# A change to a kernel

A Trainium2 kernel in raw Bass. Each change is traced through the code before it is run; then its result is given, and at the end why.

## The inputs

From the reference program:

~~~python
D_MODEL = 1024
BATCH = 1
SEQ = 512
DEPTH = 2
HEAD_DIM = 64
D_MIX = D_MODEL
HA = (D_MIX // 2) // (2 * HEAD_DIM)
HB = (D_MIX // 4) // HEAD_DIM
HC = (D_MIX // 4) // HEAD_DIM
WA = HA * 2 * HEAD_DIM
WB = HB * HEAD_DIM
WC = HC * HEAD_DIM
ROT_DIM = HEAD_DIM // 4
ROPE_THETA = 500000.0
Q_BLOCK = 128
LN_EPS = 1e-5
SUBLN_EPS = 1e-5
DEEPNORM_ALPHA = (2 * DEPTH) ** 0.25
DEEPNORM_BETA = (8 * DEPTH) ** -0.25
SPLIT_SIZES = (WA, WA, WA, WA, WB, WB, WB, HB, WB, WC, WC, WC, WC)
VALUE_SEGMENTS = (2, 6, 11)
D_IN = sum(SPLIT_SIZES)
SPLIT_POINTS = tuple(int(v) for v in np.cumsum(SPLIT_SIZES)[:-1])
DEPTH_2 = 1
A_HEADS = 4
A_HEAD_DIM = 128
IDX_HEADS = 8
IDX_DIM = 64
TOPK_MAX = 256
B_HEADS = 4
B_KEY_DIM = 128
B_VAL_DIM = 128
B_CHUNK = 64
C_HEADS = 4
C_Q_RANK = 384
C_KV_RANK = 256
C_NOPE = 128
C_ROPE = 64
C_V = 128
ROPE_THETA_2 = 10000.0
REL_BUCKETS = 32
REL_MAX_DIST = 128
D_FF = -(-8 * D_MODEL // (3 * 256)) * 256
QBLOCK = 128
EPS = 1e-6
N_BRANCH = 3
def setup_inputs(seed=0):
    out = dict(first_inputs(seed))
    for name, value in second_inputs(seed + 1).items():
        if name != "x":
            out[name + "_2"] = value
    return out
def setup_inputs(seed=0):
    import zlib
    import numpy as np
    out = dict(_drawn_inputs(seed))
    spreads = {}
    factors = {'b_forget': 51.825,
     'lambda_q1': 4.075,
     'lambda_q2': 3.062,
     'lambda_k2': 4.246,
     'subln_g': 8.0,
     'mla_q_norm_2': 8.0,
     'mla_kv_norm_2': 8.0,
     'hgrn_out_norm_2': 8.0,
     'attn_norm_2': 4.074,
     'ffn_norm_2': 5.291}
    for name, (base, spread) in spreads.items():
        noise = np.random.default_rng([zlib.crc32(name.encode()), seed]).standard_normal(out[name].shape)
        drawn = base * np.exp(spread * noise) if base else spread * noise
        out[name] = __import__('jax').numpy.asarray(drawn.astype(out[name].dtype))
    for name, factor in factors.items():
        out[name] = (out[name] * factor).astype(out[name].dtype)
    return out
~~~

## The kernel

This version passes the check below. Parts that the changes do not touch are left out, as marked.

~~~python
import math
from contextlib import ExitStack
import numpy as np
import concourse.bass as bass
from concourse import mybir
F32 = mybir.dt.float32
F32R = mybir.dt.float32r
BF16 = mybir.dt.bfloat16
I32 = mybir.dt.int32
U8 = mybir.dt.uint8
ACT = mybir.ActivationFunctionType
ALU = mybir.AluOpType
AX = mybir.AxisListType.X
P = 128
S = 512
NT = S // P
D = 1024
KD = D // P
DEPTH = 2
HD = 64
# ... lines 21 to 62 left out
def constants():
# ... lines 64 to 73 left out
    rot = (r < 2 * half)[:, None]
# ... lines 75 to 124 left out
def split_two_pi():
    rest, parts = 2 * math.pi, []
    for bits in (8, 11):
        unit = 2.0 ** (math.floor(math.log2(rest)) - bits + 1)
# ... lines 129 to 134 left out
        self.sem, self.n = sem, 0
    def on(self, ins, k=1):
# ... lines 137 to 139 left out
def plan(only_block1=False):
    steps, groups, slabs, pieces, items, units = [], [], [], [], [], []
    def slab(name, K=KD, cols=P, wide=False, split=True, **kw):
        n = 4 if wide else 1
        i = len(slabs)
        slabs.append(dict(name=name, K=K, cols=cols, wide=wide, split=split, last=None, first=None, pieces=[], each=K // n,
                          **kw))
        for q in range(n):
# ... lines 148 to 154 left out
            pieces.append(dict(slab=i, q=q, size=PIECE if "gate" in kw else 4 * elements, n=elements, split=split, after=state["after"],
                               raw=at["raw"], high=at.get("high")))
        return i
    def group(kind, slab=None, **kw):
        g = len(groups)
        groups.append(dict(kind=kind, slab=slab, g=g, **kw))
        if slab is not None:
            used(slab, g)
            if state["mid"] and kw.get("K") == KD:
                steps.append(("half", g))
                groups[g]["cut"] = 6 if kw.get("src") == "y" else KD // 2
                state["mid"]()
        if not kw.get("late"):
            steps.append(("group", g))
        return g
# ... lines 170 to 180 left out
        for _ in range(min(n, len(state["rounds"]))):
# ... lines 182 to 193 left out
        for _ in range(2 if n < len(items) and items[n]["tile"] == NT - 1 else 1):
# ... lines 195 to 218 left out
        for it in its:
# ... lines 220 to 276 left out
    for l in range(DEPTH):
# ... lines 278 to 281 left out
        steps.append(("layer", l))
        raws = {}
        def rope_raw(h, i, l=l, raws=raws):
# ... lines 285 to 291 stand in the diff
        rope_raw(0, 0)
        rope_two(0)
        rope_turn(0, 1)
        jobs = []
# ... lines 296 to 302 left out
            group("T", hold["bv"], N=512, K=KD, tile=t, dst=("V", 512), layer=l)
        for t in range(NT):
            jobs.append((lambda t=t: vv(t), 1, 0))
# ... lines 306 to 322 stand in the diff
        for c in range(2):
            for i in range(2):
                jobs.append((lambda c=c, i=i: cqk(c, i), 1, 4 * (c + 3)))
# ... lines 326 to 342 left out
        for kind, base in (("B", 0), ("C", 2)):
            for c in range(2):
                units.append(dict(kind=kind, chunk=4 + base + c, layer=l))
                for e in range(2):
                    for t in range(NT):
                        its.append(dict(kind=kind, head=2 * c + e, tile=t, K=P * (t + 1), maps=1,
                                        unit=len(units) - 1, rows=(64 * e, 64),
# ... lines 350 to 369 left out
        wide_tiles(wo, (3,), dst=("resid", 0), src="y", layer=l)
# ... lines 371 to 426 left out
    return dict(y_ready=y_ready, steps=steps, groups=groups, slabs=slabs, pieces=pieces, items=items, units=units)
# ... lines 428 to 431 left out
        for ring in ("raw", "high"):
# ... lines 433 to 436 left out
    for k, (op, arg) in enumerate(steps):
# ... lines 438 to 445 left out
    behind, before, n = {}, -1, 0
# ... lines 447 to 459 left out
        before = k
# ... lines 461 to 465 left out
def second(steps, groups, slabs, items, units, state, slab, used, group, turn_rows, wide_tiles, weave, paced, flush, new_rings, rounds):
# ... lines 467 to 474 left out
    hold, rot = {}, {}
# ... lines 476 to 481 left out
    def kpe():
        rot["kpe"] = from_rest("mpe", 0, ("raw", 0))
    jobs = [(lambda: from_rest("ak2", 0, ("ak", 0)), 1, 0)]
    for c in range(4):
        jobs.append((lambda c=c: from_rest("saq", c, ("qk", c)), 1, 0))
    for c in range(3):
        jobs.append((lambda c=c: latents_q(c), 1, 0))
    for c in range(2):
        jobs.append((lambda c=c: from_rest("mkv", c, ("ckv", c)), 1, 0))
    jobs.append((kpe, 1, 0))
    its = [dict(kind="I", head=h, tile=t, K=P * (t + 1), maps=1, unit=None, after=0)
           for t in range(NT - 1, 0, -1) for h in range(IDX_HEADS)]
# ... lines 494 to 511 left out
    raws = [group("F", s_rope, c0=128 * c, K=3, src="cq", dst=("raw", c), scale=1.0) for c in range(2)]
# ... lines 513 to 588 left out
    for kind in "MX":
# ... lines 590 to 594 left out
    jobs = []
# ... lines 596 to 602 left out
        jobs.append((lambda h=h: next_f(h + 1), 0))
        level(0, 1)
        jobs.append((lambda h=h: next_q(h + 1), 0))
        level(1, 0)
        jobs.append((next_gate, 0))
        jobs.append((lambda h=h: gate_step(h + 1, ("hg_gate_d", 0)), 0))
        level(2, 1)
        jobs.append((lambda h=h: gate_step(h + 1, ("hg_gate_a", 1)), 0))
        level(3, 0)
        jobs.append((next_gate, 1))
        jobs.append((lambda h=h: gate_step(h + 1, ("hg_gate_d", 1)), 0))
        level(4, 0)
        jobs.append((lambda h=h: hgrn_gate(h), 1))
# ... lines 616 to 618 left out
        jobs.append((lambda h=h: hgrn_turn(h), 1))
        jobs.append((next_gate, 0))
        jobs.append((lambda h=h: hgrn_state(h), 1))
        if not last:
            jobs.append((next_gate, 0))
        jobs.append((lambda h=h: hgrn_out(h), 2 * last))
        if not last:
            jobs.append((next_gate, 0))
        jobs.append((lambda h=h: hgrn_meansq(h), int(last)))
        jobs.append((lambda h=h: hgrn_norm(h), 0))
# ... lines 629 to 662 left out
        begun.append(group(what, sl, K=KD, ring=0, late=True, cols=P * (NT - 1), **(dict(chunk=0, gate=begun[0]) if begun else {})))
# ... lines 664 to 671 left out
    for i in range(N_DOWN):
# ... lines 673 to 680 left out
        steps.append(("down", dict(i=i, slabs=two)))
    for t in range(NT):
        steps.append(("final", t))
def annotate(steps, groups, items, units):
    count, y_ready = {}, []
# ... lines 686 to 692 stand in the diff
    for i, u in enumerate(units):
        u["sem"] = u["kind"] if u["kind"] in "AC" else "other"
        u["nth"] = nth(u["sem"])
        if u["kind"] == "C":
            done[(u["layer"], u["chunk"])] = ("unit", i)
    for op, arg in steps:
        if op == "gate3" and not groups[arg]["first"]:
            order.append((groups[arg]["layer"], groups[arg]["chunk"]))
        if op == "fin" and units[arg]["kind"] == "C":
            u = units[arg]
# ... lines 703 to 705 left out
        if op in ("ln_in", "ln"):
            norms += 1
            seen[arg if op == "ln_in" else arg[1]] = norms
        elif op == "group":
            gr = groups[arg]
            kind, dst = gr["kind"], gr.get("dst") or ("", 0)
            if kind == "to_hT":
                if "norm" not in gr:
                    gr["after_ln"] = seen[gr["tile"]]
                hT_groups = (hT_groups + [arg])[-2:]
                tile_groups[gr["tile"]] = tile_groups.get(gr["tile"], [])[-1:] + [arg]
            gr["hT_group"], gr["hT_tile"] = list(hT_groups), list(tile_groups.get(gr.get("tile"), []))
# ... lines 718 to 724 stand in the diff
                slot[dst] = ("group", arg)
            if dst[0] in ("V", "av"):
# ... lines 727 to 740 stand in the diff
                else:
                    last_gate = ("gated", nth("gated"))
                    done[(gr["layer"], gr["chunk"])] = last_gate
                if gr["layer"] < DEPTH:
                    gr["unit"] = max(i for i, u in enumerate(units)
                                     if u["chunk"] == gr["chunk"] and u["layer"] == gr["layer"])
            if kind == "meansq":
                units[gr["unit"]]["meansq"] = arg
                gr["nth"] = units[gr["unit"]]["nth"]
            if kind in ("gate", "ffgate"):
                gr["min_nth"] = nth("min")
            if kind == "up":
                gr["before"] = ups.get(gr["chunk"])
# ... lines 754 to 758 left out
            if dst[0] == "resid2":
                resid2[gr["tile"]] = resid2.get(gr["tile"], []) + [arg]
            if "norm" in gr:
                turned_norm[gr["norm"]] = arg + 1
            if kind in ("up", "ffgate", "ffup", "hg_state", "hg_attn", "hg_turn", "hg_out"):
                gr["nth"] = nth(kind)
            if dst[0] in ("hf", "hq"):
                slot[dst[0]] = ("group", arg)
            if gr.get("src") in ("y", "ya", "yb", "oc", "mix"):
# ... lines 768 to 773 stand in the diff
            low = nth("x_low")
            if arg[0] == "y":
                y_ready.append(done[(nth(("y", arg[1])) - 1, arg[1])])
# ... lines 777 to 780 left out
        elif op == "norm":
            if arg["nth"] >= NT:
                arg["groups"] = resid2[arg["tile"]]
            if arg["nth"] >= 2:
                arg["turned"] = turned_norm[arg["nth"] - 2]
        elif op == "scores":
            it = items[arg]
            kind, h = it["kind"], it["head"]
            if kind in "ABC":
                names = [("qk", it["q"]), ("qk", it["k"])]
                vkey = ("V", 0 if it["v"][0] < 512 else 512)
            elif kind == "I":
                names, vkey = [("qk", 4 + h // 2), ("ik", 0)], None
            elif kind == "M":
                names, vkey = [("qn", h), ("kn", h), ("qp", h // 2), ("kpe", 0)], ("V", 0)
            else:
                names, vkey = [("qk", h), ("ak", 0)], ("av", 0)
            it["operands"] = [slot[n] for n in names]
# ... lines 799 to 805 stand in the diff
    steps, groups, slabs, pieces, items, units = (
        pl[k] for k in ("steps", "groups", "slabs", "pieces", "items", "units"))
    def passed(kinds):
        at, c = [], 0
        for it in items:
# ... lines 811 to 815 left out
    for it in items:
# ... lines 817 to 820 left out
    bank_no, nth_use, before, last_use = [], [], [], {}
# ... lines 822 to 827 left out
    def use(g):
        return nth_use[g]
    with ExitStack() as ctx:
        def sb(name, shape, dt=F32):
            return ctx.enter_context(nc.sbuf_tensor(name, shape, dt))
        def sem(name):
            return ctx.enter_context(nc.semaphore(name))
# ... lines 835 to 838 left out
        qk = sb("qk", [P, 8, S])
# ... lines 840 to 844 left out
        PR = sb("probs", [P, 3, S])
        PT = sb("probs_T", [P, 2, S])
        raw = sb("raw", [P, 2, S])
# ... lines 848 to 864 left out
        xh.update(hT=hT_high, y=hT_high)
# ... lines 866 to 876 left out
        RC = sb("rows_or_spread", [P, 4, S])
        rows = RC[:, :, :].rearrange("p (a b) c -> p a (b c)", a=2)
        ckb = RC
# ... lines 880 to 882 left out
        xl.update(y=yl, ya=yl[:, 0:4, :], yb=yl[:, 4:8, :], oc=over("oc_low", RC_at, [P, 4, S]),
                  mix=over("mix_low", V_at, [P, KD, S]))
# ... lines 885 to 900 left out
        cum, cum_min = z[0:4, 0:S], z[0:4, S:2 * S]
# ... lines 902 to 909 left out
        X = W[:, SHARED_AT // 4:SHARED_END // 4].rearrange("p (c n) -> p c n", n=S)
        cqT, ckvT, qp, kpe = PR, PT, X[:, 5:7, :], X[:, 7, :]
# ... lines 912 to 940 left out
        table_out = nc.dram_tensor("bias_table", (4, 2 * P), F32, kind="Internal").ap()
        table_back = bass.AP(table_out.tensor, 0, [[1, P], [2 * P, 4], [1, P]])
        acts = [x_[:, c, :] for x_, n in ((y, 8), (mix, 8), (acts_more, 6)) for c in range(n)]
# ... lines 944 to 949 stand in the diff
            return CN[:, c:c + n]
        def gate_x(i):
            return cn(("sin1", "cos1")[i % 2])
        gates = nc.dram_tensor("gates", (N_GATES, P, S), F32, kind="Internal").ap()
# ... lines 954 to 965 left out
        group_full = sem("group_full")
        evac = [sem(f"bank_read{i}") for i in range(PROJ_BANKS if only_block1 else BANKS)]
        prep, eps_set, ident_in = sem("prep_done"), sem("eps_set"), sem("ident_in")
        N_CONSTS_IN = 16 * (1 + 2 * DEPTH + (0 if only_block1 else 11))
# ... lines 970 to 975 stand in the diff
        o_free = {k: sem(f"unit_done_{k}") for k in ("A", "C", "other")}
        sq_done = sem("squares_done")
        lam_dot, lam_exp, lam_done = sem("lam_dot"), sem("lam_exp"), sem("lam_done")
        var_done, rstd_done, ln_done = sem("var_done"), sem("rstd_done"), sem("ln_done")
# ... lines 980 to 992 left out
        table_a, table_d = sem("rope_table_scalar"), sem("rope_table_vector")
# ... lines 994 to 1004 left out
        def unit_done(eng, u):
            eng.wait_ge(o_free[units[u]["sem"]], units[u]["nth"])
# ... lines 1007 to 1083 left out
        def consumed(eng, seq):
            if seq >= len(groups):
                eng.wait_ge(down_full, seq - len(groups) + 1)
            elif seq >= 0:
                eng.wait_ge(group_full, seq + 1)
        last_B = [max((n for n, it in enumerate(items) if it["kind"] == "B" and units[it["unit"]]["layer"] == l))
                  for l in range(DEPTH)]
        first_B = min(soft1_at[n] for n, it in enumerate(items) if it["kind"] == "B")
        last_C = max(n for n, it in enumerate(items) if it["kind"] == "C")
        last_M = max((n for n, it in enumerate(items) if it["kind"] == "M"), default=None)
# ... lines 1094 to 1100 stand in the diff
        table_group = next((gr["g"] for gr in groups if gr["kind"] == "bias_table"), None)
        arg_group = {gr["what"]: gr["g"] for gr in groups if gr["kind"] == "sumsq"}
        level_group = {(gr["head"], gr["level"]): gr["g"] for gr in groups if gr["kind"] == "hg_attn"}
# ... lines 1104 to 1106 left out
        hf_group = [gr["g"] for gr in groups if (gr.get("dst") or ("",))[0] == "hf"]
        hq_group = [gr["g"] for gr in groups if (gr.get("dst") or ("",))[0] == "hq"]
        puts = sorted(level_group.values())
        arg_prev_put = dict(zip(puts[1:], puts[:-1]))
        block = ctx.enter_context(nc.Block())
        @block.sync
        def _(sp):
# ... lines 1114 to 1116 left out
            def constants_in():
# ... lines 1118 to 1124 left out
                if not only_block1:
# ... lines 1126 to 1134 left out
                    for i, b in enumerate((0, REL_BUCKETS - 1)):
                        sp.dma_start(ends[:, i, :], a["rel_bias_2"][b].partition_broadcast(P)).then_inc(pos_in, 16)
            tile_in(0)
            for i, p in enumerate(pieces):
# ... lines 1139 to 1145 left out
                if p["after"][0] == "tail" and p["raw"] < SHARED_END and p["raw"] + p["size"] > SHARED_AT:
                    sp.wait_ge(group_full, last_hgrn + 1)
# ... lines 1148 to 1155 left out
            if only_block1:
                sp.wait_ge(ln_done, n_ln)
# ... lines 1158 to 1165 left out
        def _(pool):
            wait_group = group_waits(pool)
            def lambdas(l):
                if l:
                    pool.wait_ge(lam_done, 2 * l)
# ... lines 1171 to 1178 stand in the diff
                    lambdas(arg)
                elif op == "layer" and not only_block1:
                    pool.wait_ge(table_stored, 16)
                    pool.dma_start(circulant, table_back).then_inc(table_loaded, 16)
                elif op == "soft1" and arg in last_B:
                    l = last_B.index(arg)
                    pool.wait_ge(ln_done, NT * (l + 1))
                    pool.wait_ge(soft1_done, soft1_at[last_B[l]])
                    if l == DEPTH - 1 and not only_block1:
                        pool.wait_ge(rot_done, NT * 2 * DEPTH)
                        pool.dma_start(attn_row, a["attn_norm_2"][0].partition_broadcast(P)).then_inc(attn_row_in, 16)
                    pool.dma_start(rows[:, 0, :], a["ln_g"][l].partition_broadcast(P)).then_inc(rows_in, 16)
                    pool.dma_start(rows[:, 1, :], a["ln_b"][l].partition_broadcast(P)).then_inc(rows_in, 16)
                elif op == "angles":
                    pool.wait_ge(ln_done, n_ln)
                    pool.dma_start(onehot.bitcast(I32), a["positions_2"][0].partition_broadcast(P)).then_inc(keys_in, 16)
# ... lines 1195 to 1201 left out
                elif op == "group" and arg == last_up:
                    pool.wait_ge(group_full, last_up + 1)
                    pool.dma_start(rows[:, 0, :], a["ffn_norm_2"][0].partition_broadcast(P)).then_inc(rows_in, 16)
                    pool.dma_start(rows[:, 1, :], a["final_norm_2"].partition_broadcast(P)).then_inc(rows_in, 16)
# ... lines 1206 to 1208 left out
                elif op == "split":
                    p = pieces[arg]
                    pool.wait_ge(w_high, p["nth"])
                    nc.gpsimd.tensor_tensor(piece_view(WR, p, "raw"), piece_view(WF, p, "raw"),
                                            piece_view(WR, p, "high"), ALU.subtract).then_inc(w_low, 1)
        @block.tensor
        def _(pe):
# ... lines 1216 to 1223 left out
            def arrived(q):
                if q not in seen:
                    seen.add(q)
                    p = pieces[q]
                    if p["split"]:
                        pe.wait_ge(w_low, p["nth"])
                    else:
                        pe.wait_ge(p["loaded"], p["landed"])
            for op, arg in steps:
# ... lines 1233 to 1235 left out
                elif op in ("group", "half", "early"):
                    gr = groups[arg]
                    g, kind = arg, gr["kind"]
                    ps, _ = bank_of(g)
# ... lines 1240 to 1247 left out
                    if gr["slab"] is not None:
# ... lines 1249 to 1252 left out
                        elif src == "hT":
                            for gg in (gr["early_hT"] if op == "early" else gr["hT_tile"] if kind == "T" else gr["hT_group"]):
                                wait_group(gg)
# ... lines 1256 to 1266 left out
                        for k in range(begin, end):
# ... lines 1268 to 1270 left out
                            for j, (buf, ring, x_) in enumerate(terms):
                                w_ = weight_at(buf, gr["slab"], k, ring)
# ... lines 1273 to 1277 left out
                                else:
                                    c0 = gr.get("c0", 0)
                                    mm = nc.tensor.matmul(ps[:, on], w_[:, c0:c0 + P], x_[:, k, on],
                                                          start=first, stop=last)
                        if op == "group":
                            mm.then_inc(group_full, 1)
                    elif kind == "swap":
# ... lines 1285 to 1295 stand in the diff
                    elif kind == "bias_rows":
                        pe.wait_ge(bias_ready, 1)
                        pe.wait_ge(table_loaded, 16)
                        nc.tensor.matmul(ps[:, :], circulant[:, gr["head"], :], onehot_back,
                                         start=True, stop=True).then_inc(group_full, 1)
                    elif kind == "bias":
                        wait_group(gr["rows"])
                        t = gr["tile"]
# ... lines 1304 to 1309 stand in the diff
                        mm.then_inc(group_full, 1)
                    elif kind in ("meansq", "hg_meansq"):
                        if kind == "meansq":
                            pe.wait_ge(sq_done, gr["nth"])
                        else:
                            pe.wait_ge(hg_sq, gr["head"] + 1)
                        nc.tensor.matmul(ps[:, :], cn("ones"), tg[:, 1, :],
                                         start=True, stop=True).then_inc(group_full, 1)
                    elif kind == "sumsq":
                        pe.wait_ge(lat_sq, 1 if gr["what"] == "cq" else 2)
                        for k in range(gr["K"]):
                            mm = nc.tensor.matmul(ps[:, :], cn("ones"), flat[:, k + (0 if gr["what"] == "cq" else 3), :], start=(k == 0),
                                                  stop=(k == gr["K"] - 1))
                        mm.then_inc(group_full, 1)
                    elif kind == "to_hT":
# ... lines 1325 to 1328 left out
                        else:
                            pe.wait_ge(ln_done, gr["after_ln"])
# ... lines 1331 to 1333 left out
                            mm = nc.tensor.transpose(ps[:, j * P:(j + 1) * P], row[:, k * P:(k + 1) * P], cn("ident"))
                        mm.then_inc(group_full, 1)
                    elif kind == "hg_attn":
                        h, lv = gr["head"], gr["level"]
                        if lv < 0:
                            pe.wait_ge(hg_dve, 2 * (h + 1))
                            wait_group(gr["slots"]["hq"][1])
                            _, kk, qq = by_head[h % 2]
# ... lines 1342 to 1347 left out
                        mm.then_inc(group_full, 1)
                    elif kind == "hg_turn":
# ... lines 1350 to 1352 left out
                            mm = nc.tensor.transpose(ps[:, r], hA[:, r], cn("ident"))
                        mm.then_inc(group_full, 1)
                    elif kind == "hg_state":
                        wait_group(turn_group[gr["head"]])
                        for gg in (gr["vals"][(("V", 512), t)] for t in range(NT)):
                            wait_group(gg)
# ... lines 1359 to 1364 left out
                        mm.then_inc(group_full, 1)
                    elif kind == "hg_out":
                        for gg in gr["states"]:
                            wait_group(gg)
# ... lines 1369 to 1376 left out
                        mm.then_inc(group_full, 1)
                elif op == "scores":
                    it = items[arg]
                    t, K, kind = it["tile"], it["K"], it["kind"]
                    for what, idx in it["operands"]:
                        if what == "rot":
                            pe.wait_ge(rot_done, idx)
# ... lines 1384 to 1417 left out
                            mm = nc.tensor.matmul(ps[:, 0:K], qk[:, it["head"], tq], akT[:, 0:K], start=True, stop=True)
# ... lines 1419 to 1429 left out
                        mm = nc.tensor.transpose(T[:, j * P:(j + 1) * P], PR[:, i % 3, j * P:(j + 1) * P], cn("ident"))
                    mm.then_inc(turned, 1)
                elif op == "pv":
                    it = items[arg]
                    u, t, i = it["unit"], it["tile"], turned_at[arg] - 1
# ... lines 1435 to 1437 left out
                    for gg in it["values"]:
                        wait_group(gg)
# ... lines 1440 to 1466 left out
        def _(act):
# ... lines 1468 to 1470 left out
            def link(ins):
                act.wait_ge(act_step, step.on(ins))
# ... lines 1473 to 1480 left out
            act.dma_start(rows[0:1, 0, :], a["ln_in_g"].partition_broadcast(1)).then_inc(first_rows_in, 16)
            act.dma_start(rows[0:1, 1, :], a["ln_in_b"].partition_broadcast(1)).then_inc(first_rows_in, 16)
# ... lines 1483 to 1487 left out
            for op, arg in steps:
# ... lines 1489 to 1491 left out
                elif op == "group":
                    gr = groups[arg]
                    g, kind = arg, gr["kind"]
                    ps, read = bank_of(g)
                    dst = gr.get("dst") or ("", 0)
                    if kind in ("swap", "meansq", "hg_meansq", "sumsq", "hg_attn", "hg_state", "up", "ffup") \
                            or dst[0] in ("resid", "resid2"):
                        continue
                    act.wait_ge(group_full, g + 1)
                    if kind == "T" and dst[0] == "V":
                        nc.scalar.activation(V[:, gr["tile"], dst[1]:dst[1] + gr["N"]], ps[:, 0:gr["N"]],
                                             ACT.Copy).then_inc(read, 1)
                    elif kind == "T" and dst[0] == "av":
                        nc.scalar.activation(avv[:, gr["tile"], :], ps[:, 0:P], ACT.Copy)
                        nc.scalar.activation(iw[:, gr["tile"], :], ps[:, P:P + IDX_HEADS], ACT.Copy,
                                             scale=IDX_SCALE).then_inc(read, 1)
                    elif kind == "F" and dst[0] == "raw":
# ... lines 1509 to 1514 stand in the diff
                        if dst == ("kn", 0):
                            act.wait_ge(topk_done, NT - 1)
                        nc.scalar.activation(plain[dst[0]](dst[1]), ps[:, :], ACT.Copy, scale=gr["scale"])\
                            .then_inc(read, 1)
                    elif kind == "F" and dst[0] == "cumlog":
                        if gr["nth"] > 1:
                            act.wait_ge(cum_done, gr["nth"] - 1)
                        log1p_exp_abs(cum_l, ps[0:4, :], bias=bfc[0:4, gr["layer"]:gr["layer"] + 1]).then_inc(cum_ln, 1)
                    elif kind == "bias_table":
                        nc.scalar.activation(table_row, ps[0:4, 0:2 * P], ACT.Copy).then_inc(read, 1)
                    elif kind == "bias_rows":
                        nc.scalar.activation(shifted[:, :], ps[:, :], ACT.Copy).then_inc(read, 1)
# ... lines 1527 to 1534 stand in the diff
                    elif kind == "to_hT":
                        cols = slice(gr["tile"] * P, (gr["tile"] + 1) * P)
                        nc.scalar.activation(xh["hT"][:, 4 * gr["half"]:4 * gr["half"] + 4, cols],
                                             ps[:, :].rearrange("p (k t) -> p k t", k=4), ACT.Copy).then_inc(x_high, 1)
                    elif kind == "gate":
                        if gr["tg_rot"]:
                            act.wait_ge(rot_done, gr["tg_rot"])
# ... lines 1542 to 1556 left out
                    elif kind == "sigmoid":
                        i = gr["nth"]
                        if i == 0:
                            act.wait_ge(rot_done, n_swaps)
                        if i >= 2:
                            act.wait_ge(gates_out[i % 2], 16 * (i // 2))
                        nc.scalar.activation(gate_x(i), ps[:, :], ACT.Copy).then_inc(read, 1)
                    elif kind == "hg_turn":
                        nc.scalar.activation(hF, ps[:, :], ACT.Copy).then_inc(read, 1)
                    elif kind == "hg_out":
                        nc.scalar.activation(y[:, 4 + gr["head"], :], ps[:, :], ACT.Copy).then_inc(read, 1)
                        act.wait_ge(read, use(g))
# ... lines 1569 to 1619 left out
                elif op == "trans":
# ... lines 1621 to 1625 left out
                    nc.scalar.activation(PT[:, i % 2, 0:it["K"]], T[:, 0:it["K"]], ACT.Copy).then_inc(turned_out, 1)
# ... lines 1627 to 1691 left out
                elif op == "hg_gate_a":
# ... lines 1693 to 1696 left out
                    else:
                        _, hK, _ = by_head[h % 2]
# ... lines 1699 to 1709 left out
                elif op == "hg_decay":
                    h = arg
                    hB, _, _ = by_head[h % 2]
                    b8 = hB.rearrange("p (n c) -> p n c", c=CHUNK)
                    act.wait_ge(group_full, level_group[(h, LEVELS - 2)] + 1)
                    nc.scalar.activation(dec, b8[:, :, CHUNK - 1], ACT.Exp)
                    nc.scalar.activation(hQD, hB, ACT.Exp).then_inc(hg_de, 1)
                elif op == "hg_norm":
                    g = head_meansq[arg]
                    act.wait_ge(group_full, g + 1)
                    root(tg[:, 1, :], bank_of(g)[0][:, :], P, 1).then_inc(bank_of(g)[1], 1)
                elif op == "tail":
                    act.wait_ge(group_full, tail_group)
# ... lines 1723 to 1729 left out
                elif op == "split":
# ... lines 1731 to 1733 left out
                    nc.scalar.activation(piece_view(WR, p, "high"), piece_view(WF, p, "raw"), ACT.Copy).then_inc(w_high, 1)
                elif op == "split_x":
# ... lines 1736 to 1743 left out
                    elif name == "act":
                        wait_group(ffup_group[k0])
                        if k0 >= EARLY:
                            act.wait_ge(group_full, ffup_group[-1] + 1)
                        nc.scalar.activation(acts_high[k0], acts[k0], ACT.Copy).then_inc(x_high, 1)
                        continue
                    nc.scalar.activation(xh[name][:, k0:k0 + n, :], whole[name][:, k0:k0 + n, :], ACT.Copy).then_inc(x_high, 1)
# ... lines 1751 to 1757 left out
        def _(dve):
# ... lines 1759 to 1761 left out
            def link(ins):
                dve.wait_ge(dve_step, step.on(ins))
# ... lines 1764 to 1768 left out
            def layernorm(src, t, nth, rows_need):
# ... lines 1770 to 1773 left out
                dve.wait_ge(var_done, nth)
                if not rows_need:
# ... lines 1776 to 1782 left out
                    dve.wait_ge(rstd_done, nth)
# ... lines 1784 to 1787 left out
                    ins.then_inc(ln_done, 1)
# ... lines 1789 to 1791 left out
                dve.wait_ge(rstd_done, nth)
                nc.vector.scalar_tensor_tensor(h_tok[:, t, :], h_tok[:, t, :], lnv[:, 1:2], rows[:, 1, :],
                                               ALU.mult, ALU.add).then_inc(ln_done, 1)
            for op, arg in steps:
                if op == "group":
                    gr = groups[arg]
                    g, kind = arg, gr["kind"]
                    ps, read = bank_of(g)
                    dst = gr.get("dst") or ("", 0)
                    if kind == "swap":
                        r = raw[:, gr["ring"], :]
                        dve.wait_ge(group_full, g + 1)
# ... lines 1804 to 1816 stand in the diff
                        cols = slice(gr["tile"] * P, (gr["tile"] + 1) * P)
                        dve.wait_ge(x_high, n_x)
                        k = slice(4 * gr["half"], 4 * gr["half"] + 4)
                        nc.vector.tensor_tensor(xl["hT"][:, k, cols], ps[:, :].rearrange("p (k t) -> p k t", k=4),
                                                xh["hT"][:, k, cols], ALU.subtract).then_inc(read, 1)
                    elif kind == "F" and dst[0] == "cumlog":
# ... lines 1823 to 1828 stand in the diff
                        link(nc.vector.tensor_tensor(cum_min, cum_min, cum_l, ALU.subtract))
                        nc.vector.tensor_tensor_scan(cum, cum_min, cum_min, 0.0, ALU.add, ALU.min).then_inc(cum_done, 1)
                    elif kind == "gate":
# ... lines 1832 to 1836 left out
                    elif kind == "up":
                        dve.wait_ge(group_full, g + 1)
                        sigma = gate_view(pieces[slabs[gr["slab"]]["pieces"][0]])
                        o = mix[:, gr["chunk"], :]
                        if gr["branch"] == 0:
                            nc.vector.tensor_tensor(o, ps[:, :], sigma, ALU.mult).then_inc(read, 1)
                        else:
                            e = tg[:, gr["ring"], :]
                            nc.vector.tensor_tensor(e, ps[:, :], sigma, ALU.mult).then_inc(read, 1)
                            dve.wait_ge(read, use(g))
# ... lines 1847 to 1849 left out
                            nc.vector.tensor_tensor(o, o, e, ALU.add).then_inc(mix_done, 1)
                    elif kind == "ffgate":
# ... lines 1852 to 1858 left out
                        nc.vector.tensor_tensor(e, ps[:, :], e, ALU.mult).then_inc(read, 1)
                    elif kind == "ffup":
                        dve.wait_ge(group_full, g + 1)
                        wait_group(gr["gate"])
                        nc.vector.tensor_tensor(acts[gr["chunk"]], ps[:, :], tg[:, gr["ring"], :], ALU.mult).then_inc(read, 1)
                    elif kind == "T" and dst[0] == "resid":
                        dve.wait_ge(group_full, g + 1)
                        half = dst[1]
                        x = h_tok[:, gr["tile"], 512 * half:512 * half + 512]
                        nc.vector.scalar_tensor_tensor(x, x, ALPHA, ps[:, :], ALU.mult, ALU.add).then_inc(read, 1)
                        dve.wait_ge(read, use(g))
                    elif kind == "T" and dst[0] == "resid2":
                        dve.wait_ge(group_full, g + 1)
# ... lines 1872 to 1877 stand in the diff
                        .then_inc(sig_min, 1)
                elif op == "gate2":
                    gr = groups[arg]
                    ps, read = bank_of(arg)
# ... lines 1882 to 1884 left out
                    nc.vector.tensor_tensor(o, ps[:, :], tg[:, 0, :], ALU.mult).then_inc(read, 1)
                elif op == "gate3":
                    gr = groups[arg]
                    if not gr["first"]:
                        dve.wait_ge(bank_of(arg)[1], use(arg))
# ... lines 1890 to 1903 left out
                    h, t = gr["head"], gr["tile"]
# ... lines 1905 to 1911 left out
                elif op == "soft1":
# ... lines 1913 to 1934 left out
                            .then_inc(soft1_done, 1)
                        continue
                    h = it["head"]
# ... lines 1938 to 1945 stand in the diff
                        link(nc.vector.scalar_tensor_tensor(l, s_, SPARSE_SCALE, b_at(h, it["tile"]), ALU.mult, ALU.add))
                    nc.vector.tensor_reduce(nmax[:, c:c + 1], l, AX, ALU.max, negate=True).then_inc(soft1_done, 1)
# ... lines 1948 to 1969 left out
                        if it["head"] == 0 and it["tile"] == 1:
# ... lines 1971 to 1989 left out
                        dve.wait_ge(soft2_done, max(n for n, it in enumerate(items) if it["kind"] == "I" and it["tile"] == t) + 1)
# ... lines 1991 to 2011 left out
                elif op == "layer":
# ... lines 2013 to 2015 left out
                    for i in range(2):
                        nc.vector.tensor_tensor_reduce(lam_in[:, 2 * i, :], lam_in[:, 2 * i, :], lam_in[:, 2 * i + 1, :],
                                                       1.0, 0.0, ALU.mult, ALU.add, lam_s[:, i:i + 1]).then_inc(lam_dot, 1)
                    dve.wait_ge(lam_exp, l + 1)
                    link(nc.vector.tensor_tensor(lam_s[:, 4:5], lam_s[:, 2:3], lam_s[:, 3:4], ALU.subtract))
                    nc.vector.tensor_scalar(lam, lam_s[:, 4:5], lam_init, None, ALU.add).then_inc(lam_done, 1)
                    nc.vector.tensor_scalar(gcol, gin[:, l:l + 1], 1.0 - lam_init, None, ALU.mult).then_inc(lam_done, 1)
                    dve.wait_ge(lam_done, 2 * (l + 1))
                elif op == "prep":
                    dve.wait_ge(consts_in, N_CONSTS_IN)
                    dve.wait_ge(staged_in, 32)
                    nc.vector.tensor_copy(identb[:, :], cn("ident")).then_inc(prep, 1)
# ... lines 2028 to 2055 left out
                elif op == "angles":
# ... lines 2057 to 2074 left out
                    for o, shift in ((sin_, 0.0), (cos_, 0.25)):
                        turn = tg[:, 0, :]
# ... lines 2077 to 2095 left out
                elif op == "latent":
                    wait_group(arg_group[arg])
                    x, gg, n = (cqT, mq_g, 3) if arg == "cq" else (ckvT, mkv_g, 2)
# ... lines 2099 to 2102 left out
                elif op == "hg_gate_d" and arg[1] == 0:
# ... lines 2104 to 2111 left out
                    hB, hK, _ = by_head[h % 2]
# ... lines 2113 to 2116 left out
                elif op == "hg_gate_d":
                    h = arg[0]
                    dve.wait_ge(hg_act, 2 * h + 2)
                    hB, hK, _ = by_head[h % 2]
# ... lines 2121 to 2125 left out
                elif op == "hg_diff":
                    h, lv = arg
                    hB, _, _ = by_head[h % 2]
# ... lines 2129 to 2139 left out
                elif op == "hg_level":
# ... lines 2141 to 2143 left out
                    _, hK, hQ = by_head[h % 2]
# ... lines 2145 to 2153 left out
                elif op == "hg_put":
                    gr = groups[arg]
                    ps, read = bank_of(arg)
# ... lines 2157 to 2163 left out
                elif op == "hg_decay":
                    h = arg
                    _, hK, hQ = by_head[h % 2]
# ... lines 2167 to 2170 left out
                elif op == "hg_chain":
# ... lines 2172 to 2174 left out
                    for n in range(NCH - 1):
                        ps, read = bank_of(gs[n % 2])
# ... lines 2177 to 2224 left out
~~~

## The check

Each version is built for the chip and then run in the instruction-level simulator with its race detector on. The run must end, and the outputs must be finite and agree with the reference within bounds. A version can fail by a data race, a semaphore race, a deadlock, NaN or inf, wrong values, a read of memory that it has not written, or a refusal by the build. The simulator fills memory that was never written with NaN and refuses most reads of bytes that still belong to an earlier tile.

## Change 1, to the kernel above

~~~diff
--- before.py
+++ after.py
@@ -285,7 +285,7 @@
             raws[i] = group("F", slab("ak" if i else "aq", c0=128 * h, layer=l), K=KD, dst=("raw", i),
                             scale=HD ** -0.5 if i == 0 else 1.0, layer=l)
         def rope_turn(h, i, raws=raws):
-            group("swap", raw=raws[i], dst=("qk", 2 * h + i), ring=i, table=0)
+            steps.append(("rope", dict(raw=raws[i], dst=2 * h + i, ring=i)))
         def rope_two(h):
             rope_raw(h, 1)
             rope_turn(h, 0)
@@ -306,17 +306,19 @@
         jobs.append((lambda: cum_log(), 1, 0))
         def cum_log(l=l):
             group("F", slab("bf", layer=l), K=KD, dst=("cumlog", 0), layer=l)
-        def cum_groups(l=l):
-            for h in range(4):
-                group("spread_cum", head=h)
+        def cum_turned():
             group("turn_cum")
-        jobs.append((cum_groups, 0.5, 0))
         def bqk(c, i, l=l):
             group("F", slab("bqk", c0=256 * i + 128 * c, layer=l), K=KD, dst=("qk", 2 * c + i),
                   scale=HD ** -0.5 if i == 0 else 1.0, layer=l)
+        def bqk_first(i, l=l):
+            bqk(0, i)
+            steps.append((("cum_out", "cum_in")[i], l))
         for c in range(2):
             for i in range(2):
-                jobs.append((lambda c=c, i=i: bqk(c, i), 1, 4 * (c + 1)))
+                jobs.append(((lambda c=c, i=i: bqk(c, i)) if c else lambda i=i: bqk_first(i), 1, 4 * (c + 1)))
+            if c == 0:
+                jobs.append((cum_turned, 0.1, 0))
         def cqk(c, i, l=l):
             group("F", slab("cqk", c0=256 * i + 128 * c, layer=l), K=KD, dst=("qk", 4 + 2 * c + i),
                   scale=HD ** -0.5 if i == 0 else 1.0, layer=l)
@@ -686,7 +688,7 @@
     def nth(key):
         count[key] = count.get(key, 0) + 1
         return count[key]
-    hT_groups, tile_groups, norms = [], {}, 0
+    hT_groups, tile_groups, norms, turned_by_product = [], {}, 0, 0
     slot, values, cums, seen = {}, {}, {}, {}
     ffups, resid2, turned_norm, ups = [], {}, {}, {}
     last_gate, done, order, parts_of = None, {}, [], {}
@@ -718,7 +720,7 @@
             if dst[0] == "raw":
                 gr["raw_free"] = count.get("swap", 0)
             if kind == "swap":
-                gr["nth"] = nth("swap")
+                gr["nth"] = turned_by_product = nth("swap")
                 slot[dst] = ("rot", gr["nth"])
                 gr["tg_gate"] = last_gate
             if kind == "F" and dst[0] not in ("raw", "cumlog"):
@@ -727,14 +729,12 @@
                 values[(dst, gr["tile"])] = arg
             if dst[0] == "cumlog":
                 gr["nth"] = nth("cumlog")
-            if kind == "spread_cum":
-                cums[gr["head"]] = arg
-                gr["nth"] = count["cumlog"]
             if kind == "turn_cum":
                 cums["turn"] = arg
+                gr["nth"] = count["cumlog"]
             if kind == "gate":
                 gr["nth"] = nth("gate")
-                gr["tg_rot"] = count.get("swap", 0)
+                gr["tg_rot"] = turned_by_product
                 gr["last_gate"] = last_gate
                 if gr["first"]:
                     last_gate = ("group", arg)
@@ -768,6 +768,10 @@
                 gr["chunks_low"] = [parts_of[(gr["src"], k)] for k in range(gr["K"])]
             gr["slots"] = dict(slot) if kind.startswith("hg_") else None
             gr["vals"] = dict(values) if kind.startswith("hg_") else None
+        elif op == "rope":
+            arg["nth"] = nth("swap")
+            slot[("qk", arg["dst"])] = ("rot", arg["nth"])
+            groups[arg["raw"]]["rope"] = arg
         elif op == "early":
             groups[arg]["early_hT"] = list(hT_groups)
         elif op == "split_x":
@@ -799,7 +803,7 @@
             if vkey:
                 it["values"] = [values[(vkey, t)] for t in range(it["tile"] + 1)][-2:]
             if kind == "B":
-                it["cums"] = [cums[h], cums["turn"]]
+                it["turned_cum"] = cums["turn"]
     return y_ready
 def two_blocks(nc, a, out, only_block1=False):
     pl = plan(only_block1)
@@ -944,6 +948,7 @@
         acts_low = [x_[:, c, :] for x_, n in ((yl, 8), (xl["mix"], 8), (more_low, 6)) for c in range(n)]
         acts_high = [x_[:, c, :] for x_, n in ((early_high, EARLY), (xh["hT"], 8), (xl["hT"], 6)) for c in range(n)]
         whole = {"y": y, "ya": y[:, 0:4, :], "yb": y[:, 4:8, :], "oc": oc, "mix": mix}
+        cum_rows = nc.dram_tensor("cum_rows", (DEPTH, 4, S), F32, kind="Internal").ap()
         x_spill = nc.dram_tensor("x_spill", (S, D), F32, kind="Internal").ap()
         def cn(name):
             c, n = CONST_AT[name]
@@ -970,6 +975,8 @@
         rot_done = sem("rotated")
         gate_ln, gate_min, gate_sig, gated = sem("gate_ln"), sem("gate_min"), sem("gate_sigmoid"), sem("gated")
         cum_ln, cum_done = sem("cum_ln"), sem("cum_done")
+        cum_stored, cum_spread = sem("cum_stored"), sem("cum_spread")
+        partner_in, qk_cleared = sem("rope_partner_in"), sem("qk_cleared")
         scores_full, soft1_done, exp_done = sem("scores_full"), sem("soft1_done"), sem("exp_done")
         soft2_done, stick_done = sem("soft2_done"), sem("stick_done")
         turned, turned_out, pv_done = sem("turned"), sem("turned_out"), sem("pv_done")
@@ -1094,7 +1101,7 @@
         last_up = max((gr["g"] for gr in groups if gr["kind"] == "up"), default=None)
         n_ln = NT * (DEPTH + 1)
         ffup_group = [gr["g"] for gr in groups if gr["kind"] == "ffup"]
-        n_swaps = sum(gr["kind"] == "swap" for gr in groups)
+        n_swaps = sum(gr["kind"] == "swap" for gr in groups) + sum(op == "rope" for op, _ in steps)
         sig_group = [gr["g"] for gr in groups if gr["kind"] == "sigmoid"]
         last_hgrn = max((gr["g"] for gr in groups if gr["kind"] == "hg_out"), default=None)
         n_gated = sum(gr["kind"] == "gate" and not gr["first"] for gr in groups)
@@ -1171,8 +1178,16 @@
                 for i, name in enumerate(("lambda_q1", "lambda_k1", "lambda_q2", "lambda_k2")):
                     pool.dma_start(lam_in[:, i, :], a[name][l].partition_broadcast(P)).then_inc(lam_loaded, 16)
             lambdas(0)
+            nc.gpsimd.memset(qk[:, :, :], 0.0).then_inc(qk_cleared, 1)
             for op, arg in steps:
-                if op == "group" and arg == table_group:
+                if op == "cum_out":
+                    pool.wait_ge(cum_done, arg + 1)
+                    pool.dma_start(cum_rows[arg], cum).then_inc(cum_stored, 16)
+                elif op == "cum_in":
+                    pool.wait_ge(cum_stored, 16 * (arg + 1))
+                    pool.wait_ge(ln_done, NT * (arg + 1))
+                    pool.dma_start(ckb[:, :, :], cum_rows[arg].partition_broadcast(P)).then_inc(cum_spread, 16)
+                elif op == "group" and arg == table_group:
                     wait_group(arg)
                     pool.dma_start(table_out, table_row).then_inc(table_stored, 16)
                 elif op == "layer" and arg:
@@ -1285,11 +1300,6 @@
                         wait_group(gr["raw"])
                         nc.tensor.matmul(ps[:, :], cn(f"swap{gr['table'] + 1}"), raw[:, gr["ring"], :],
                                          start=True, stop=True).then_inc(group_full, 1)
-                    elif kind == "spread_cum":
-                        pe.wait_ge(cum_done, gr["nth"])
-                        h = gr["head"]
-                        nc.tensor.matmul(ps[:, :], cn("ident")[0:4, h:h + 1].to_broadcast([4, P]), cum,
-                                         start=True, stop=True).then_inc(group_full, 1)
                     elif kind == "bias_table":
                         nc.tensor.matmul(ps[0:4, 0:2 * P], table_in[0:REL_BUCKETS, :], z[0:REL_BUCKETS, 2 * P + S:STAGED_Z],
                                          start=True, stop=True).then_inc(group_full, 1)
@@ -1304,6 +1314,7 @@
                         nc.tensor.matmul(ps[:, 0:P * (t + 1)], shifted[:, t * P:(t + 1) * P], onehot[:, 0:P * (t + 1)],
                                          start=True, stop=True).then_inc(group_full, 1)
                     elif kind == "turn_cum":
+                        pe.wait_ge(cum_done, gr["nth"])
                         for t in range(NT):
                             mm = nc.tensor.transpose(ps[:, 4 * t:4 * t + 4], cum[:, t * P:(t + 1) * P],
                                                      cn("ident")[0:4, 0:4])
@@ -1509,6 +1520,13 @@
                         if gr["raw_free"]:
                             act.wait_ge(rot_done, gr["raw_free"])
                         nc.scalar.activation(raw[:, dst[1], :], ps[:, :], ACT.Copy, scale=gr["scale"]).then_inc(read, 1)
+                        if "rope" in gr:
+                            act.wait_ge(read, use(g))
+                            act.wait_ge(qk_cleared, 1)
+                            for r in (0, 8, HD, HD + 8):
+                                from_ = r + 8 if r % HD == 0 else r - 8
+                                act.dma_start(qk[r:r + 8, gr["rope"]["dst"], :], raw[from_:from_ + 8, dst[1], :])\
+                                    .then_inc(partner_in, 16)
                     elif kind == "F" and dst[0] in plain:
                         if dst == ("qn", 0):
                             act.wait_ge(spilled, 16 * NT)
@@ -1527,8 +1545,6 @@
                     elif kind == "bias":
                         nc.scalar.activation(b_at(gr["head"], gr["tile"]), ps[:, 0:P * (gr["tile"] + 1)], ACT.Copy)\
                             .then_inc(read, 1)
-                    elif kind == "spread_cum":
-                        nc.scalar.activation(ckb[:, gr["head"], :], ps[:, :], ACT.Copy).then_inc(read, 1)
                     elif kind == "turn_cum":
                         nc.scalar.activation(cqc[:, :, :], ps[:, 0:4 * NT].rearrange("p (t h) -> p t h", h=4),
                                              ACT.Copy).then_inc(read, 1)
@@ -1804,13 +1820,11 @@
                         wait_group(gr["raw"])
                         if gr["tg_gate"]:
                             passed_token(dve, wait_group, gr["tg_gate"])
-                        if gr["nth"] > 1:
-                            dve.wait_ge(rot_done, gr["nth"] - 1)
-                        if gr["table"]:
-                            dve.wait_ge(table_a, 2)
+                        dve.wait_ge(rot_done, gr["nth"] - 1)
+                        dve.wait_ge(table_a, 2)
                         nc.vector.tensor_tensor(tg[:, 0, :], ps[:, :], cn("sin1"), ALU.mult).then_inc(read, 1)
                         link(nc.vector.tensor_tensor(r, r, cn("cos1"), ALU.mult))
-                        o = {"qk": lambda d: qk[:, d, :], "kpe": lambda d: kpe, "qp": lambda d: qp[:, d, :]}[dst[0]](dst[1])
+                        o = kpe if dst[0] == "kpe" else qp[:, dst[1], :]
                         nc.vector.tensor_tensor(o, tg[:, 0, :], r, ALU.add).then_inc(rot_done, 1)
                     elif kind == "to_hT":
                         n_x += 1
@@ -1823,6 +1837,8 @@
                         n_cum += 1
                         dve.wait_ge(group_full, g + 1)
                         b = bfc[0:4, gr["layer"]:gr["layer"] + 1]
+                        if n_cum > 1:
+                            dve.wait_ge(cum_stored, 16 * (n_cum - 1))
                         dve.wait_ge(cum_ln, n_cum)
                         nc.vector.tensor_scalar(cum_min, ps[0:4, :], b, 0.0, ALU.add, ALU.min).then_inc(read, 1)
                         dve.wait_ge(read, use(g))
@@ -1872,6 +1888,13 @@
                         dve.wait_ge(x_back, 16 * NT)
                         x = h_tok[:, gr["tile"], 512 * dst[1]:512 * dst[1] + 512]
                         nc.vector.tensor_tensor(x, x, ps[:, :], ALU.add).then_inc(read, 1)
+                elif op == "rope":
+                    r, o = raw[:, arg["ring"], :], qk[:, arg["dst"], :]
+                    wait_group(arg["raw"])
+                    dve.wait_ge(partner_in, 64 * arg["nth"])
+                    nc.vector.tensor_tensor(o, o, cn("sin1"), ALU.mult)
+                    link(nc.vector.tensor_tensor(r, r, cn("cos1"), ALU.mult))
+                    nc.vector.tensor_tensor(o, o, r, ALU.add).then_inc(rot_done, 1)
                 elif op == "sig_min":
                     dve.wait_ge(sig_ln, arg + 1)
                     nc.vector.scalar_tensor_tensor(gate_x(arg), gate_x(arg), 0.0, gate_e[:, :], ALU.min, ALU.subtract)\
@@ -1938,8 +1961,8 @@
                     if kind == "B":
                         if soft1_at[n] == first_B:
                             dve.wait_ge(table_stored, 16)
-                        for gg in it["cums"]:
-                            wait_group(gg)
+                        dve.wait_ge(cum_spread, 16 * (units[it["unit"]]["layer"] + 1))
+                        wait_group(it["turned_cum"])
                         link(nc.vector.scalar_tensor_tensor(l, s_, cqc[:, it["tile"], h:h + 1], ckb[:, h, 0:K],
                                                             ALU.add, ALU.subtract))
                     else:
~~~

### Trace

1. Hunks in order.
 - `rope_turn`: the `"swap"` PE group becomes a `("rope", ...)` step for `qk[2*h+i]`, ring `i`.
 - `cum_groups` becomes `cum_turned`. The four `spread_cum` groups go, and `bqk_first` appends `cum_out` and `cum_in`.
 - `annotate`: `turned_by_product` is new, `turn_cum` takes `nth`, the rope step takes `nth("swap")` and marks its raw group, and items get `turned_cum`.
 - Allocation: DRAM `cum_rows` (2,4,512); semaphores `cum_stored`, `cum_spread`, `partner_in`, `qk_cleared`. `n_swaps` counts both kinds.
 - Pool: memset of `qk`; two DMAs, `cum` to `cum_rows` and `cum_rows` to `ckb`.
 - PE: `spread_cum` removed; `turn_cum` waits `cum_done`.
 - ACT: four DMAs per rope from `raw` to `qk`, each `partner_in` +16; the `spread_cum` copy is removed.
 - DVE: swap branch only for kpe and qp; a `cum_stored` wait; a new `rope` branch; B scores wait on `cum_spread`.

2. Rope step order. `rope_raw(0, 0)` emits raw group 0. `rope_two(0)` runs `rope_raw(h, 1)` and then `rope_turn(h, 0)`. Then `rope_turn(0, 1)` follows. The steps are therefore raw0, raw1, rope(nth 1), rope(nth 2). In `annotate`, `gr["raw_free"] = count.get("swap", 0)` is evaluated at the raw groups, before any rope has been counted, so both raw groups have `raw_free` = 0.

3. Partner addresses. For r = 0, `from_` = 8; r = 8, 0; r = 64, 72; r = 72, 64. With rotary width 16 and half 8 these exchange the halves for both 64-row maps. Each DMA is [8, 512] fp32, SBUF to SBUF, legal on the ACT queue. The sign of the rotation must sit in `sin1` rather than in `swap1`; the building lines of both are left out, so this is undecided here.

4. Is anything read unwritten in `qk`? Rows 16–63 and 80–127 get no DMA, but DVE multiplies all 128 rows: `tensor_tensor(o, o, cn("sin1"), ALU.mult)`. The memset `nc.gpsimd.memset(qk[:, :, :], 0.0)` fills them. ACT waits `qk_cleared` before the DMAs, and DVE waits on those DMAs, so the fill precedes the read. In layer 1 these rows hold finite values from the B and C projections; a zero sine there gives zero, the contents of `sin1` in those rows being left out.

5. Can `raw` be overwritten under its DMA? DVE's `r * cos1` comes after `dve.wait_ge(partner_in, 64 * arg["nth"])`. The next raw evacuation into the ring waits `rot_done`. That closes provided the `partner_in` wait really means the named DMAs have landed; this is the point to test next.

6. What can meet `partner_in >= 64`? On ACT, raw group 0 runs `act.wait_ge(group_full, g + 1)`, skips the `raw_free` wait because it is 0, copies, waits `read`, waits `qk_cleared`, and issues DMAs 1–4. It does not wait for them.
 - ACT then reaches raw group 1: `group_full`, again no `rot_done` wait, a copy into `raw[:, 1, :]`, and DMAs 5–8, all incrementing the same `partner_in`.
 - PE's second raw product needs only its weights, hT and a free bank, none of which follows from rope 1 in the printed lines.
 - Eight DMAs totalling 128 can thus be in flight while DVE stands at `wait_ge(partner_in, 64)`.

7. Does queue order rescue this? All eight issue from ACT. The Trainium skill's DMA page states that completion is not FIFO per issuing engine, that a DMA's +16 is made up of engine increments plus an immediate 16−k, and that two DMAs in flight sharing one semaphore can pass a wait before the first has landed. With 8 partitions, k is 8, so each DMA adds 8 at issue: eight issues alone bring 64. The wait for rope 1 can then be met with none of its data confirmed. The skill's advice is one semaphore per slot in flight; here `partner_in` is a single semaphore across both rings.

8. Does another line order raw1's DMAs behind rope 1's wait? The two ACT groups themselves wait only on `group_full`, `read` and `qk_cleared`, and none of these is raised by DVE's rope 1. So the increments of DMAs 5–8 are unordered with DVE's wait for 64. For rope 2, the wait for 128 is the full total at that time and is sound unless later raws have already issued. A later raw with a nonzero `raw_free` waits for `rot_done` at the count then reached; the hidden job lines decide which. The kernel elsewhere splits such counters by slot, as in `gates_out[i % 2]`.

9. The consequence for data: DVE could multiply `qk[:, 0, :]` by the sine while a DMA is still writing its rows, and could overwrite `raw` while a DMA reads it. That is the same fault seen as memory accesses.

10. The cum path. Pool waits `cum_done >= l+1`, stores with +16, then waits `cum_stored >= 16*(l+1)` before the reload. Each is the only store outstanding, since `dve.wait_ge(cum_stored, 16 * (n_cum - 1))` holds back layer 1's scan. `cum_spread` is 16 per layer, and layer 1's reload follows layer 0's use through `ln_done >= 8`. The `rows` alias of `ckb` is covered by the same wait, `NT * (arg + 1)` norms. No race shows here.

11. Removed waits. `spread_cum` carried PE's `cum_done` wait; `turn_cum` now takes it with `nth = count["cumlog"]`. The swap branch's unconditional `wait_ge(rot_done, nth-1)` and `table_a` serve block 2 only, because only kpe and qp remain. The gate's `tg_rot` becomes 0 in block 1; ropes do not touch `tg`, so nothing is lost.

12. Deadlock? Pool at `cum_out` waits for the `cumlog` group, which is earlier in `steps`; `cum_in` waits for norms that are earlier too. The rope waits on DMAs issued from groups earlier in `steps`. No cycle appears in the printed lines.

13. DVE neighbours in rope: the sine product, a linked cosine product, then the sum. The linked wait is on a later DVE instruction than the sine product, on a strict FIFO engine, so the sum also follows the first product. All operands are SBUF, starting at partition 0.

14. Weighing. The first rope of layer 0 already has two sets of four DMAs on `partner_in`, with a wait at half their sum, and no line orders the second set behind that wait. This is met before any B score, and the race detector should see a wait that different increments can satisfy. The unread sign convention is a lesser risk and would come later. The forecast is a semaphore race on `partner_in`, with a data race on `qk` as its other face.

Verdict before the run: it fails with a semaphore race (chance of passing: 10 in 100).

### Result

The version failed with a semaphore race.

~~~text
SemaphoreRace: Activation (I-10181) increments semaphore 139:rope_partner_in from 64 to 80 and is not ordered after DVE (I-13621)'s wait for it >= 64, which can be met by Activation (I-10158) (incremented it to 16), Activation (I-10159) (incremented it to 32), Activation (I-10160) (incremented it to 48), Activation (I-10161) (incremented it to 64) and also by Activation (I-10159) (incremented it to 32), Activation (I-10160) (incremented it to 48), Activation (I-10161) (incremented it to 64) and this update: on hardware the wait may pass after either.
~~~

## Trying a fix

Steps 6 to 8 of the trace found this fault. DVE (I-13621) waits for 64 on `rope_partner_in`; Activation I-10158 to I-10161 can meet that wait, but so can I-10159 to I-10161 with I-10181, whose update takes 64 to 80.

~~~diff
--- before.py
+++ after.py
@@ -771,4 +771,5 @@
         elif op == "rope":
             arg["nth"] = nth("swap")
+            arg["ring_nth"] = nth(("rope_ring", arg["ring"]))
             slot[("qk", arg["dst"])] = ("rot", arg["nth"])
             groups[arg["raw"]]["rope"] = arg
@@ -977,5 +978,5 @@
         cum_ln, cum_done = sem("cum_ln"), sem("cum_done")
         cum_stored, cum_spread = sem("cum_stored"), sem("cum_spread")
-        partner_in, qk_cleared = sem("rope_partner_in"), sem("qk_cleared")
+        partner_in, qk_cleared = [sem(f"rope_partner_in{i}") for i in range(2)], sem("qk_cleared")
         scores_full, soft1_done, exp_done = sem("scores_full"), sem("soft1_done"), sem("exp_done")
         soft2_done, stick_done = sem("soft2_done"), sem("stick_done")
@@ -1527,5 +1528,5 @@
                                 from_ = r + 8 if r % HD == 0 else r - 8
                                 act.dma_start(qk[r:r + 8, gr["rope"]["dst"], :], raw[from_:from_ + 8, dst[1], :])\
-                                    .then_inc(partner_in, 16)
+                                    .then_inc(partner_in[dst[1]], 16)
                     elif kind == "F" and dst[0] in plain:
                         if dst == ("qn", 0):
@@ -1892,5 +1893,5 @@
                     r, o = raw[:, arg["ring"], :], qk[:, arg["dst"], :]
                     wait_group(arg["raw"])
-                    dve.wait_ge(partner_in, 64 * arg["nth"])
+                    dve.wait_ge(partner_in[arg["ring"]], 64 * arg["ring_nth"])
                     nc.vector.tensor_tensor(o, o, cn("sin1"), ALU.mult)
                     link(nc.vector.tensor_tensor(r, r, cn("cos1"), ALU.mult))
~~~

Each ring's wait now counts exactly the four copies of its own rope. The next copies on that ring follow ACT's `rot_done` wait, which likely covers the ring's previous rope, since the swap version needed the same order to keep `raw` intact. One semaphore is added. The remaining risk is a fault hidden behind the race: a wrong sign if `sin1` does not carry what `swap1` did, or a race on the cum path. Chance of passing: 77 in 100.

The patched version passed the check.

The pass confirms that separate counts per ring remove the semaphore race and that no second fault shows in the simulator; the patched version was not run on a chip. The patch cures the fault: each wait counts only its own ring's copies. It adds no wait and gives up no overlap and no part of the change. That `rot_done` covers the ring's previous rope rests on left-out job lines, as the forecast's "likely" allows.

## Why change 1 failed

The deciding rule is that, for DMA increments on one semaphore, an increment which a wait did not count is safe only when ordered after the wait, or after the increments that the wait counted. The Trainium skill's DMA page agrees that two DMAs in flight on one semaphore can meet a wait early. DMAs 5 to 8 are ordered after neither. Before the change, DVE waited `group_full` for a PE product, so no rope took its partner rows from a DMA.

A chip would be exposed to stale partner rows, since the 8 that each DMA adds at issue lets eight DMAs in flight on one semaphore bring 64 before the first four have landed; not run.

The trace in hindsight. The forecast was right. Steps 2, 6 and 8 decided it, and they hold. Step 7's recount holds too: k = 8 gives 8 at issue per DMA, and eight issues give 64. Step 9's data race is the other face of the same fault, and the patched version shows none. Steps 3 and 4 left the contents of `sin1` open; the patched version keeps them and passes, which settles that for the simulator. Steps 8 and 12 rest partly on left-out job order.

To carry over. When DMAs replace a compute step and fill several ring slots, check whether the next slot's DMAs are ordered after the wait on the earlier slot's, or after the increments that this wait counts. If they are ordered after neither and the wait does not count them as well, a shared counting semaphore does not identify whose data landed.
